# A change to a kernel

A Trainium2 kernel in raw Bass. Each change is traced through the code before it is run; then its result is given, and at the end why.

## The inputs

From the reference program:

~~~python
D_MODEL = 1024
BATCH = 1
SEQ = 256
DEPTH = 1
HEAD_DIM = 128
N_HEADS_MOBA = 8
N_HEADS_GDN = 8
MOBA_WIDTH = N_HEADS_MOBA * HEAD_DIM
GDN_WIDTH = N_HEADS_GDN * HEAD_DIM
MOBA_BLOCK = 256
MOBA_TOPK = 3
MOBA_Q_CHUNK = 32
GDN_CHUNK = 64
CONV_WIDTH = 4
ROPE_THETA = 10000.0
D_FF = -(-8 * D_MODEL // (3 * 256)) * 256
PLE_DIM = 256
EPS = 1e-6
IN_SIZES = (MOBA_WIDTH, MOBA_WIDTH, MOBA_WIDTH, 3 * GDN_WIDTH, GDN_WIDTH,
            N_HEADS_GDN, N_HEADS_GDN, D_MODEL, D_MODEL)
IN_SPLITS = tuple(int(s) for s in np.cumsum(IN_SIZES)[:-1])
IN_WIDTH = int(sum(IN_SIZES))
MEM_LEN = 256
DA_HEADS = 4
DA_QK_DIM = 64
DA_V_DIM = 2 * DA_QK_DIM
DA_WIDTH = DA_HEADS * DA_V_DIM
QK_WIDTH = DA_HEADS * 2 * DA_QK_DIM
POOL_WINDOWS = (2, 4, 8, 16)
POOL_GROUPS = len(POOL_WINDOWS)
POOL_WIDTH = D_MODEL - DA_WIDTH
POOL_GROUP_DIM = POOL_WIDTH // POOL_GROUPS
MIX_WIDTH = DA_WIDTH + POOL_WIDTH
IN_WIDTH_2 = 2 * QK_WIDTH + DA_WIDTH + POOL_WIDTH
ROPE_THETA_2 = 500000.0
def setup_inputs(seed=0):
    out = dict(first_inputs(seed))
    for name, value in second_inputs(seed + 1).items():
        if name != "x":
            out[name + "_2"] = value
    return out
def setup_inputs(seed=0):
    import zlib
    import numpy as np
    out = dict(_drawn_inputs(seed))
    spreads = {}
    factors = {'g_mix_pre_2': 4.329,
     'lambda_q1_2': 8.0,
     'lambda_k1_2': 4.389,
     'lambda_q2_2': 3.741,
     'lambda_k2_2': 2.784,
     'g_subln_2': 8.0,
     'g_mix_post_2': 5.521,
     'g_x_pre_2': 6.352,
     'g_mem_2': 4.304,
     'g_x_post_2': 19.439,
     'g_ffn_pre_2': 12.866,
     'g_ffn_post_2': 31.523}
    for name, (base, spread) in spreads.items():
        noise = np.random.default_rng([zlib.crc32(name.encode()), seed]).standard_normal(out[name].shape)
        drawn = base * np.exp(spread * noise) if base else spread * noise
        out[name] = __import__('jax').numpy.asarray(drawn.astype(out[name].dtype))
    for name, factor in factors.items():
        out[name] = (out[name] * factor).astype(out[name].dtype)
    return out
~~~

## The kernel

This version passes the check below. Parts that the changes do not touch are left out, as marked.

~~~python
from contextlib import ExitStack
import numpy as np
import concourse.bass as bass
from concourse import mybir
F32 = mybir.dt.float32
F32R = mybir.dt.float32r
I32 = mybir.dt.int32
ALU = mybir.AluOpType
ACT = mybir.ActivationFunctionType
AX = mybir.AxisListType
P = 128
SEQ = 256
NT = SEQ // P
D = 1024
KD = D // P
HD = 128
GH = 4
# ... lines 18 to 21 left out
EPS = 1e-6
# ... lines 23 to 68 left out
    def mark(self, *name):
        self.n += 1
        if name:
            self.names[name] = self.n
        return self.sem, 1
# ... lines 74 to 77 left out
    for gr in range(2):
# ... lines 79 to 109 left out
def weight_units(w):
# ... lines 111 to 113 left out
    def rows(step, m):
# ... lines 115 to 139 left out
    for step in SCHEDULE:
        if step in EMBEDDED:
# ... lines 142 to 147 left out
def build(nc, a, out, known):
# ... lines 149 to 154 left out
    for n, (step, j, _) in enumerate(UNITS):
# ... lines 156 to 175 left out
    with ctx:
# ... lines 177 to 200 left out
        def big(name, kb, shape, dt=F32):
            return place(name, shape, dt, B + int(kb * KB))
        TOKENS = [P, NT, GH, HD]
        x0 = big("x0", 0, [P, NT, D])
        z = big("z", 0, [P, NT, D])
# ... lines 206 to 221 stand in the diff
        kTa = big("kTa", 64, [P, GH, SEQ])
        pr = big("pr", 68, [P, GH, 3 * P])
        prT = big("prT", 74, [P, GH, 3 * P])
        qeT = big("qeT", 80, [P, GH, HD])
        Dm = big("Dm", 82, TOKENS)
        AT = big("AT", 86, TOKENS)
# ... lines 228 to 238 stand in the diff
        hm = big("hm", 40, [P, NT, 512])
        gA = big("gA", 44, [P, D])
        gB = big("gB", 48, [P, D])
# ... lines 242 to 279 left out
        ident, tri, ones = square(0), square(1), square(2)
# ... lines 281 to 289 left out
        def tiny(n):
            free[0] += n
            assert free[0] <= 960
            return small[:, free[0] - n:free[0]]
        def over(ap, n):
            return ap.unsqueeze(2).to_broadcast([P, ap.shape[1], n])
# ... lines 296 to 298 left out
        rv = tiny(16)
# ... lines 300 to 310 left out
        ba = tiny(32)
        dtb, alog = tiny(8), tiny(8)
        beta, g = tiny(16), tiny(16)
        tA, tB = tiny(16), tiny(16)
        ss_p = tA[:, 0:4]
        gc, eg = tiny(8), tiny(8)
# ... lines 317 to 322 stand in the diff
        ang, kk, sn, cs = tiny(16), tiny(16), tiny(16), tiny(16)
        snr, csr = kk, ang
        psc = tiny(4)
        r1, floor = tiny(8), tiny(8)
# ... lines 327 to 334 left out
        Q = [ctx.enter_context(nc.psum_tensor(f"Q{n}", [P, 512], F32)) for n in range(4)]
        diff_banks = [[Q[0], Q[1], Q[2]], [Q[3], L[0], L[2]]]
        tensor_done, scalar_done, vector_done = sem("tensor_done"), sem("scalar_done"), sem("vector_done")
# ... lines 338 to 340 left out
        PE = Done(tensor_done, known.get("pe"))
        AC = Done(scalar_done, known.get("act"))
        VE = Done(vector_done, known.get("dve"))
# ... lines 344 to 348 left out
        def fed(step, units=None):
# ... lines 350 to 364 left out
        def _(sp):
            for t in range(NT):
                sp.dma_start(x0[:, t, :], a["x"][0][t * P:(t + 1) * P, :]).then_inc(landed[f"x{t}"], 16)
            for n, (step, _, src) in enumerate(UNITS):
# ... lines 369 to 372 left out
                if n == RAW - 1:
# ... lines 374 to 377 left out
                    sp.dma_start(gnorm, row(a["gdn_norm"][0], HD)).then_inc(landed["gnorm"], 16)
# ... lines 379 to 397 left out
        def _(pe):
            mm, turn = nc.tensor.matmul, nc.tensor.transpose
# ... lines 400 to 553 left out
            def fill(step, i, ks=None):
                n = FIRST[FILLING[step][0]] + i
                f, j = next((f, n - FIRST[f]) for f in FILLING[step] if FIRST[f] <= n <= LAST[f])
                banks, free_ = inside[f]
                if j == 0:
                    for wt in free_:
                        pe.wait_ge(*wt)
                if f == ("proj_a",):
                    row_unit(f, j, yH, yL, KD)
                else:
                    column_unit(f, j, banks, ks=ks)
# ... lines 565 to 615 left out
            def keys(step, banks, between=None):
                for pair in range(2):
                    if pair and between:
                        between()
                    for k in range(KD):
# ... lines 621 to 624 left out
                        for ct in (pair, pair + 2):
                            bank = banks[ct // 2][:, (ct % 2) * SEQ:(ct % 2 + 1) * SEQ]
# ... lines 627 to 632 left out
            def turn_probs(j, bank):
# ... lines 634 to 636 left out
                last.then_inc(*PE.mark(("probs",), "probs turned", j))
# ... lines 638 to 640 left out
            def cross_turn(t):
                for half in range(2):
                    pe.wait_ge(*AC(("xq",), t, half))
                    if t == 1:
                        pe.wait_ge(*(VE(("cross",), "heads", 0) if half == 0 else AC(("cross",), "heads", 0)))
                    for i in range(4):
                        last = turn(Q[half][:, i * P:(i + 1) * P], cq[:, t, (4 * half + i) * P:(4 * half + i + 1) * P], ident)
                    last.then_inc(*PE.mark(("cross",), "turned", t, half))
            def cross_scores(t):
                step = ("cross",)
                for i in range(GH):
                    if i == 0:
                        pe.wait_ge(*VE(step, "heads", t))
                    elif i == 2:
                        pe.wait_ge(*AC(step, "heads", t))
                        pe.wait_ge(*AC(("xq",), t, 1))
                    bank = L[2 * t + i // 2][:, (i % 2) * SEQ:(i % 2 + 1) * SEQ]
# ... lines 658 to 661 left out
            def cross_probs(t):
                step = ("cross",)
                for j in range(2):
                    pe.wait_ge(*VE(step, "probs", t, j))
                    if t == 0 and j == 1:
                        pe.wait_ge(*AC(step, "heads", 1))
                    for i in range(GH):
                        last = turn(Q[2 * t + j][:, i * P:(i + 1) * P], cp[:, t, i, j * P:(j + 1) * P], ident)
                    last.then_inc(*PE.mark(step, "probs turned", t, j))
# ... lines 671 to 682 left out
            def conv(gr, part, inside_=None):
# ... lines 684 to 690 left out
                if late:
# ... lines 692 to 698 left out
                    for k in range(KD):
                        if k % 2 == 0:
                            pe.wait_ge(w_lo_there, n0 + k // 2 + 1)
                        wH, wL = unit(n0 + k // 2, 2)
                        for ct in (0, 2):
# ... lines 704 to 710 stand in the diff
                        wH, wL = unit(n0 + k // 2, 2)
                        for ct in (pair, pair + 2):
                            bank = conv_bank(gr, part, ct)
                            sH, sL = wH[:, k % 2, ct * P:(ct + 1) * P], wL[:, k % 2, ct * P:(ct + 1) * P]
                            mm(bank, sH, uH[:, k, :], start=k == 0, stop=False)
                            mm(bank, sH, uL[:, k, :], start=False, stop=False)
# ... lines 717 to 722 left out
            def first_conv():
# ... lines 724 to 736 left out
                for j in range(4):
                    wH, wL = unit(n0 + j, 2)
                    pe.wait_ge(w_lo_there, n0 + j + 1)
                    for k in (2 * j, 2 * j + 1):
                        for ct in range(4):
                            last = mm(conv_bank(0, 0, ct), wL[:, k % 2, ct * P:(ct + 1) * P], uH[:, k, :], start=False, stop=k == KD - 1)
# ... lines 743 to 749 stand in the diff
                last.then_inc(*PE.mark(step, "o", 1))
            for step in SCHEDULE:
                kind = step[0]
                if kind == "u":
# ... lines 754 to 756 left out
                    pe.wait_ge(landed["ident"], 16)
                    pe.wait_ge(landed["cwr"], 16)
                    pe.wait_ge(landed["ln0"], 16)
                    turn(L[3][:, 0:n], cwr[0:n, :], ident[0:n, 0:n]).then_inc(*PE.mark(step, "taps"))
                    warm(5)
                    for t in range(NT):
                        for j in range(4):
# ... lines 764 to 766 left out
                            if t == 1:
                                last.then_inc(*PE.mark(step, "turned", j))
# ... lines 769 to 777 left out
                elif kind == "rates":
                    pe.wait_ge(*VE(("ba",), "turned"))
# ... lines 780 to 787 left out
                elif kind == "tok":
                    gr = step[1]
                    for part in range(3):
                        for t in range(NT):
                            b = part * NT + t
                            pe.wait_ge(*AC(("conv", gr, part), "silu"))
# ... lines 794 to 800 stand in the diff
                                last = turn(Q[b % 3][:, i * P:(i + 1) * P], C[:, part * GH + i, t * P:(t + 1) * P], ident)
                            last.then_inc(*PE.mark(step, "turned", part, t))
                    fill(step, 2)
                    fill(step, 3)
                elif kind == "decay":
# ... lines 806 to 813 left out
                    for t in range(NT):
                        pe.wait_ge(*VE(("tri", gr), t))
                        mm(Q[t][:], ones, trg[:, t, :, :].rearrange("p h d -> p (h d)"), start=True, stop=True).then_inc(*PE.mark(step, "rows", t))
                    fill(step, 2)
                    fill(step, 3)
# ... lines 819 to 845 stand in the diff
                    for b in range(4):
                        part, pair = b // 2, b % 2
                        pe.wait_ge(*VE(("moba", gr, part), "rope", 1))
                        pe.wait_ge(*VE(("feat", gr), "attn", 1, 1))
# ... lines 850 to 852 left out
                        last.then_inc(*PE.mark(step, "turned", b))
                    fill(step, 0)
                    pe.wait_ge(*AC(step, "heads", 3))
# ... lines 856 to 864 left out
                    for b, j in enumerate((0, 1, 2)):
# ... lines 866 to 870 left out
                        last.then_inc(*PE.mark(step, "probs turned", b))
# ... lines 872 to 874 left out
                    for i in range(GH):
                        bank = Q[3 if i < 2 else 0]
# ... lines 877 to 883 left out
                elif kind == "inv":
# ... lines 885 to 897 left out
                    for l in range(1, LEVELS):
# ... lines 899 to 913 left out
                        last.then_inc(*PE.mark(step, "X", l))
                        if l > 1:
# ... lines 916 to 919 left out
                            last.then_inc(*PE.mark(step, "turned", l))
                        fill(step, l + 1, (0,))
                        pe.wait_ge(*VE(step, "X", l))
# ... lines 923 to 935 left out
                elif kind == "scan":
                    gr = step[1]
                    iv = ("inv", gr)
                    fill(iv, LEVELS, (1,))
                    pe.wait_ge(*AC(iv, "TT"))
# ... lines 941 to 952 stand in the diff
                    for i in range(GH):
                        last = mm(Q[0][:, i * P:(i + 1) * P], aT[:, 0, i, :], vn[:, 0, i, :], start=True, stop=True)
# ... lines 955 to 981 left out
                elif kind == "ffn":
# ... lines 983 to 992 left out
                    if c > 0:
                        prev = ("ffn", blk, c - 1)
                        pe.wait_ge(*VE(prev, "hidden", 1))
                        for j in range(2):
# ... lines 997 to 1000 left out
                            last.then_inc(*PE.mark(prev, "turned", j))
                    for j in range(half, 2 * half):
                        column_unit(step, j, [L[1], L[3]] if c < 5 else [Q[1], Q[0]], n)
                elif kind == "down":
# ... lines 1005 to 1008 left out
                    for k in range(KF - TAIL):
                        if k == 1:
# ... lines 1011 to 1014 left out
                            last.then_inc(*PE.mark(prev, "turned", 0))
# ... lines 1016 to 1110 left out
                elif kind == "cross":
                    values = ("xkv", 3)
# ... lines 1113 to 1122 left out
        def _(act):
            made = [0]
            copy, actf = nc.scalar.copy, nc.scalar.activation
# ... lines 1126 to 1172 left out
            def cross_exp(t):
                for i in range(GH):
                    n_ = t * GH + i
# ... lines 1176 to 1232 left out
            def fill(step, i):
                split_up_to(FIRST[FILLING[step][0]] + i + SPLIT)
# ... lines 1235 to 1238 left out
            for step in SCHEDULE:
# ... lines 1240 to 1244 left out
                if kind == "u":
                    act.wait_ge(*VE(step, "warm"))
                    actf(rt, rt, ACT.Square).then_inc(*AC.mark(step, "warm"))
                    for t in range(NT):
                        act.wait_ge(landed[f"x{t}"], 16)
                        actf(xn0[:, t, :], x0[:, t, :], ACT.Square, accum_out=ss[:, t:t + 1]).then_inc(*AC.mark(step, "ss", t))
# ... lines 1251 to 1258 left out
                    for j in (1, 3):
                        act.wait_ge(*PE(step, "turned", j))
# ... lines 1261 to 1264 left out
                elif kind == "rates":
# ... lines 1266 to 1268 left out
                    actf(beta.rearrange("p (t n) -> p t n", t=NT), bav[:, :, 0:8], ACT.Sigmoid).then_inc(*AC.mark(step, "beta"))
                    act.wait_ge(landed["alog"], 16)
                    actf(alog, alog, ACT.Exp).then_inc(*AC.mark(step, "alog"))
                    act.wait_ge(*VE(step, "abs"))
                    actf(Q[2][:, 0:16], Q[2][:, 0:16], ACT.Exp, scale=-1.0).then_inc(*AC.mark(step, "exp"))
# ... lines 1274 to 1278 left out
                elif kind == "decay":
                    fill(step, 0)
                    silu(step[1], 2)
                    fill(step, 1)
                    act.wait_ge(*VE(step, "gc"))
# ... lines 1284 to 1320 stand in the diff
                    _, gr, part = step
                    if part == 2:
                        act.wait_ge(*fed(step))
                        if gr == 1:
                            act.wait_ge(*PE(("att", 0), "out", 1))
                        for t in range(NT):
# ... lines 1327 to 1341 stand in the diff
                    for b in range(4):
                        act.wait_ge(*PE(step, "turned", b))
                        actf(outs[b], Q[b][:].rearrange("p (h d) -> p h d", h=2), ACT.Copy,
                             scale=float(HD) ** -0.5 if b < 2 else 1.0).then_inc(*AC.mark(step, "heads", b))
                    fill(step, 0)
                    for t in range(NT):
                        for i in range(GH):
# ... lines 1349 to 1352 left out
                            n_ = t * GH + i
                            act.wait_ge(*VE(step, "max", 1 + i // 2 if t else 0))
                            actf(p_, q_, ACT.Exp, bias=nm[:, n_:n_ + 1], accum_out=rs[:, n_:n_ + 1]).then_inc(*AC.mark(step, "exp", t, i))
                    for i in range(1, 4):
                        fill(step, i)
                    for b in range(3):
                        act.wait_ge(*PE(step, "probs turned", b))
                        copy(prT[:, :, b * P:(b + 1) * P], Q[b][:].rearrange("p (h d) -> p h d", h=GH)).then_inc(*AC.mark(step, "probs", b))
                    for b in range(2):
                        act.wait_ge(*PE(step, "out", b))
                        copy(yH[:, gr * GH + 2 * b:gr * GH + 2 * b + 2, :], Q[3 if b == 0 else 0][:].rearrange("p (h d) -> p h d", h=2)).then_inc(*AC.mark(step, "hi", b))
# ... lines 1364 to 1372 left out
                elif kind == "inv":
                    fill(step, 0)
                    diagonal = (slice(0, HALF), slice(HALF, P))
                    for t in range(NT):
                        act.wait_ge(*PE(step, "T0", t))
                        copy(T[:, t], Q[t][:, 0:GH * HALF].rearrange("p (h d) -> p h d", h=GH)).then_inc(*AC.mark(step, "T", 0, t))
                    for l in range(1, LEVELS):
                        fill(step, l)
                        if l > 1:
                            act.wait_ge(*PE(step, "turned", l))
                            bank = Q[0] if l % 2 else Q[2]
                            copy(Td[:].rearrange("p t a b d -> p (t a b d)"), bank[:]).then_inc(*AC.mark(step, "Td", l))
                    for odd, of in enumerate(diagonal):
                        turned = Q[2][of, :].rearrange("p (n b d) -> p n b d", n=NT * 2, b=2)
                        for b, d in enumerate(diagonal):
                            last = copy(TT[d, :, :, d].rearrange("p t h d -> p (t h) d")[:, odd::2], turned[:, :, b, :])
# ... lines 1389 to 1397 stand in the diff
                    copy(S[:], Q[3][:].rearrange("p (h d) -> p h d", h=GH)).then_inc(*AC.mark(step, "S"))
                    gr = step[1]
                    for t in range(NT):
                        act.wait_ge(*PE(step, "o", t))
                        ot = Q[t][:].rearrange("p (h d) -> p h d", h=GH)
                        actf(sq[t][:], ot, ACT.Square).then_inc(*AC.mark(step, "sq", t))
# ... lines 1404 to 1429 left out
                elif kind == "down":
                    prev = ("ffn", step[1], 5)
                    if step[1] == 1:
# ... lines 1433 to 1435 left out
                        for j in range(4):
                            act.wait_ge(*PE(("mem",), "turned", j))
# ... lines 1438 to 1442 left out
                        act.wait_ge(*PE(("p",), "turned"))
                        copy(pH[:], Q[3][:].rearrange("p (k n) -> p k n", k=2)).then_inc(*AC.mark(("p",), "hi"))
# ... lines 1445 to 1453 left out
                        act.wait_ge(*VE(("angles",), "lam sums"))
                        actf(lam[:, 0:2], lam[:, 0:2], ACT.Exp).then_inc(*AC.mark(("angles",), "lam"))
# ... lines 1456 to 1498 left out
                elif kind == "ffn":
# ... lines 1500 to 1515 left out
                    for c_ in todo:
# ... lines 1517 to 1527 left out
                        for j in range(2 if c_ < 5 else 1):
                            act.wait_ge(*PE(prev, "turned", j))
                            bank = Q[2 * ((c_ + 1) % 2) + j]
# ... lines 1531 to 1575 left out
                elif kind == "diff":
                    for m in range(2):
                        for t in range(NT):
                            for i in range(GH):
# ... lines 1580 to 1583 left out
                                n_ = m * 8 + t * GH + i
# ... lines 1585 to 1611 left out
                elif kind == "dnorm":
                    split_past(("xkv", 2), 3)
                    for t in range(NT):
                        act.wait_ge(*PE(step, "turned", t))
                        copy(uH[:, 0:4, t * P:(t + 1) * P], Q[1 + t][:].rearrange("p (k n) -> p k n", k=4)).then_inc(*AC.mark(step, "hi", t))
                    values_out(2, [Q[0], Q[3]])
                    split_freed(("out2",), KD - TAIL - 1)
                elif kind == "xq":
                    split_freed(step, KD - TAIL - 1)
                    def queries(t, c):
                        act.wait_ge(*(PE(step, "bank", 2 * t + c) if 2 * t + c < 3 else fed(step)))
# ... lines 1623 to 1633 left out
                elif kind == "cross":
                    values = ("xkv", 3)
# ... lines 1636 to 1650 left out
        def _(dve):
            V = nc.vector
            def v(ins, *name):
                ins.then_inc(*VE.mark(*name))
                dve.wait_ge(vector_done, VE.n)
            def vector_next(ins, *name):
                ins.then_inc(*VE.mark(*name))
                dve.wait_ge(vector_done, VE.n - 1)
            def settle():
                dve.wait_ge(vector_done, VE.n)
            def tt(out_, x_, y_, op, *name):
                v(V.tensor_tensor(out_, x_, y_, op), *name)
            def ts(out_, x_, s1, s2_, op0, op1, *name):
                if op1 is None:
                    v(V.tensor_scalar(out_, x_, s1, None, op0), *name)
                else:
                    v(V.tensor_scalar(out_, x_, s1, s2_, op0, op1), *name)
            def stt(out_, x_, s_, y_, op0, op1, *name):
                v(V.scalar_tensor_tensor(out=out_, in0=x_, scalar=s_, in1=y_, op0=op0, op1=op1), *name)
            def rsqrt(dst, src, *name, bank=None):
                n = src.shape[1]
                t_ = rt[:, 0:n]
                y = dst if bank is None else bank[:, 0:n]
                ts(y.bitcast(I32), src.bitcast(I32), -0.5, 1597463007.0, ALU.mult, ALU.add)
                for i in range(3):
                    stt(t_, src, -0.5, y, ALU.mult, ALU.mult)
                    tt(t_, t_, y, ALU.mult)
                    stt(dst if i == 2 else y, t_, 1.5, y, ALU.add, ALU.mult, *(name if i == 2 else ()))
            def rsqrt_one(dst, src, *name):
                y, t_, u_ = dst, rt[:, 0:1], rt[:, 1:2]
                ts(y.bitcast(I32), src.bitcast(I32), -0.5, ROOT_MAGIC, ALU.mult, ALU.add)
                ts(t_, y, src, y, ALU.mult, ALU.mult)
                ts(u_, t_, ROOT_CUBIC[0], t_, ALU.subtract, ALU.mult)
# ... lines 1684 to 1690 stand in the diff
                                            uH[:, 4 * half:4 * half + 4, t * P:(t + 1) * P].bitcast(F32), ALU.subtract), step, "lo", t, half)
            def lo_wide(step, dH, dL, tiles=range(4)):
                for j in tiles:
                    dve.wait_ge(*AC(step, "hi", j))
                    tt(dL[:, 2 * j:2 * j + 2, :], Q[j][:].rearrange("p (k n) -> p k n", k=2), dH[:, 2 * j:2 * j + 2, :].bitcast(F32),
                       ALU.subtract, step, "lo", j)
            def heads(bank, n=GH):
                return bank[:].rearrange("p (h d) -> p h d", h=n)
            def mixed_probs(t):
                dve.wait_ge(*AC(("probs",), "exp", 1, t, 3))
                v(V.reciprocal(ri[:, t * GH:(t + 1) * GH], rs[:, 8 + t * GH:8 + (t + 1) * GH]))
                for i in range(GH):
                    n_ = t * GH + i
                    ts(ri[:, n_:n_ + 1], ri[:, n_:n_ + 1], rs[:, n_:n_ + 1], lam[:, 2:3], ALU.mult, ALU.mult)
                for i in range(GH):
                    n_ = t * GH + i
# ... lines 1707 to 1743 left out
            def roped(step, t):
                _, gr, part = step
                if t == 0:
                    dve.wait_ge(*fed(step))
                    if gr == 1 and part == 0:
                        dve.wait_ge(*PE(("att", 0), "turned", 3))
# ... lines 1750 to 1761 left out
            for step in SCHEDULE:
                kind = step[0]
                if kind == "u":
# ... lines 1765 to 1776 left out
                    for j in range(4):
                        if j % 2:
                            dve.wait_ge(*AC(step, "hi", 2 * j + 1))
                        else:
                            dve.wait_ge(*PE(step, "turned", j))
# ... lines 1782 to 1794 left out
                    v(V.tensor_copy(baT[0:16, :], Q[0][0:16, 0:SEQ]), step, "turned")
# ... lines 1796 to 1811 left out
                elif kind == "conv":
                    _, gr, part = step
                    cwv = cw[:, 0:CONV * 24].rearrange("p (j t) -> p j t", j=CONV)
                    if part == 0 and gr == 1:
                        dve.wait_ge(*PE(("feat", 0), "kk", 1, 1))
                    for ct in range(4):
# ... lines 1818 to 1820 left out
                        dst = C[:, part * GH + ct, :]
                        ts(dst, src, cwv[:, 3, tile:tile + 1], None, ALU.mult, None)
                        for back in range(1, CONV):
                            j = CONV - 1 - back
                            name = (step, "taps done") if back == CONV - 1 and ct == 3 else ()
# ... lines 1826 to 1845 stand in the diff
                        for t in range(NT):
                            roped(step, t)
                elif kind == "tri":
# ... lines 1849 to 1852 left out
                    else:
                        dve.wait_ge(*PE(("scan", 0), "o", 1))
                    v(V.tensor_copy(Q[2][:, 0:16], g))
                    for t in range(NT):
                        tt(trg[:, t], each(tri, GH), over(gv[:, t, :], P), ALU.mult, step, t)
                elif kind == "decay":
                    gcv = gc.rearrange("p (t h) -> p t h", t=NT)
                    dve.wait_ge(*PE(step, "gc"))
                    v(V.tensor_copy(gcv, Q[3][:, 0:16].rearrange("p (t h) -> p t h", t=NT)[:, :, 0:GH]), step, "gc")
                    for t in range(NT):
# ... lines 1863 to 1898 stand in the diff
                    tt(heads(Q[0]), heads(Q[0]), each(neg_qk, GH), ALU.add)
                    v(V.tensor_reduce(nm[:, 0:GH], heads(Q[0]), AX.X, ALU.max, negate=True), step, "max", 0)
                    for pair in range(2):
                        dve.wait_ge(*PE(step, "scores", 1 + pair))
                        src = heads(Q[1 + pair], 2)
                        tt(src[:, :, P:SEQ], src[:, :, P:SEQ], each(neg_qk, 2), ALU.add)
# ... lines 1905 to 1923 left out
                elif kind == "inv":
# ... lines 1925 to 1932 left out
                    for l in range(1, LEVELS):
                        A = [Q[2], Q[3]] if l % 2 else [Q[0], Q[1]]
                        dve.wait_ge(*PE(step, "X", l))
                        if l == LEVELS - 1:
                            v(V.tensor_copy(stored(0), blocks(A[0])), step, "X", l)
# ... lines 1938 to 1941 left out
                        for odd in range(2):
                            if l == LEVELS - 1:
                                vector_next(V.tensor_scalar(TT[lower, :, :, upper].rearrange("p t h d -> p (t h) d")[:, odd::2], blocks(A[odd])[lower],
                                                            -1.0, None, ALU.mult), step, "TT", odd)
                            else:
                                T_ = T[:].rearrange("p t h d -> p (t h) d")[:, odd::2]
                                vector_next(V.tensor_tensor(T_, T_, blocks(A[odd]), ALU.subtract), step, "T", l, odd)
# ... lines 1949 to 1957 stand in the diff
                            dve.wait_ge(*AC(step, "S"))
                        v(V.tensor_reduce(soP, sq[t][:], AX.X, ALU.add), step, "sum", t)
# ... lines 1960 to 1967 stand in the diff
                    for t in range(NT):
                        for c in range(2):
                            b = 2 * t + c
                            dve.wait_ge(*(PE(step, "bank", b) if b < 3 else fed(step)))
                            gt = gs[:, t, c * 512:(c + 1) * 512]
                            vector_next(V.tensor_tensor(gt, gt, L[2 * t + c][:], ALU.mult), step, "mul", 2 * t + c)
                elif kind == "proj_b":
                    dve.wait_ge(*AC(("gb", 1)))
                    def merged(t, c):
                        b = 2 * t + c
                        dve.wait_ge(*(PE(("proj_b",), "bank", b) if b < 3 else fed(("proj_b",))))
# ... lines 1979 to 2068 left out
                elif kind == "down":
                    if step[1] == 1:
# ... lines 2071 to 2088 left out
                        pos_, ang_, kk_, sn_, cs_ = (Q[0][:, 16 * n:16 * n + m] for n, m in enumerate((NT, 16, 16, 16, 16)))
# ... lines 2090 to 2127 left out
                elif kind == "diff":
                    for m in range(2):
# ... lines 2130 to 2133 left out
                        for pair in range(2):
                            dve.wait_ge(*PE(step, "scores", m, 1 + pair))
                            src, n_ = heads(diff_banks[m][1 + pair], 2), 8 * m + GH + 2 * pair
# ... lines 2137 to 2151 left out
                        v(V.tensor_reduce(L[1][:, t * GH:(t + 1) * GH], dsq[t][:], AX.X, ALU.add), step, "sum", t)
                elif kind == "dnorm":
# ... lines 2154 to 2156 left out
                    for t in range(NT):
                        for i in range(GH):
                            n_ = t * GH + i
# ... lines 2160 to 2165 left out
                elif kind == "cross":
# ... lines 2167 to 2169 left out
                    def largest(t):
                        for pair in range(2):
                            dve.wait_ge(*PE(step, "scores", t, pair))
                            n_ = t * GH + 2 * pair
# ... lines 2174 to 2212 left out
~~~

## The check

Each version is built for the chip and then run in the instruction-level simulator with its race detector on. The run must end, and the outputs must be finite and agree with the reference within bounds. A version can fail by a data race, a semaphore race, a deadlock, NaN or inf, wrong values, a read of memory that it has not written, or a refusal by the build. The simulator fills memory that was never written with NaN and refuses most reads of bytes that still belong to an earlier tile. The race detector takes semaphore waits and drains, with what follows from them, as order. Queue order serves between TensorE's matmuls and transposes, except in the row-tile case below; on another engine it does not order a compute instruction's write after an earlier compute instruction's read, whatever the distance. It also counts as data races, when nothing orders them, two engines on one PSUM bank and 32-partition quadrant, reads included; two matmuls from different row tiles of one tiling mode into one bank and quadrant; and two Pool instructions in which different Q7 cores both read or both write the same 16 partitions, the cores being counted from each operand's start partition. A wait on an engine's compute instruction covers its earlier compute instructions. Most reads of SBUF or PSUM bytes last written under another tensor's name are refused, padding included.

## Change 1, to the kernel above

~~~diff
--- before.py
+++ after.py
@@ -206,16 +206,14 @@
         gs = big("gs", 8, [P, NT, D])
         o = big("o", 16, [P, NT, D])
         C = big("C", 24, [P, 3 * GH, SEQ])
-        kT = big("kT", 24, TOKENS)
-        kbqT = big("kbqT", 28, [P, NT, GH, 2, HD])
-        gsb = big("gsb", 24, [P, NT, D])
-        tok = big("tok", 36, [P, NT, 3, GH, HD])
+        gsb = big("gsb", 36, [P, NT, D])
+        vtok = big("vtok", 44, TOKENS)
         mtok = big("mtok", 48, [P, 3, NT, GH, HD])
         T = big("T", 60, [P, NT, GH, HALF])
         Td = big("Td", 62, [P, NT, 2, 2, HALF])
         TT = big("TT", 64, TOKENS)
         X = big("X", 68, [P, 2, NT, 2, HALF])
-        kb = big("kb", 72, TOKENS)
+        rowsE = big("rowsE", 72, [P, GH, HD])
         vn = big("vn", 76, TOKENS)
         xn0 = big("xn0", 60, [P, NT, D])
         qTa = big("qTa", 60, [P, GH, SEQ])
@@ -228,11 +226,10 @@
         aT = big("aT", 90, TOKENS)
         kbe = big("kbe", 94, [P, GH, HD])
         kdec = big("kdec", 96, [P, GH, HD])
-        qe = big("qe", 98, [P, GH, HD])
         S = big("S", 72, [P, GH, HD])
         wT = big("wT", 74, [P, GH, HD])
         sq = [big("sq0", 98, [P, GH, HD]), big("sq1", 60, [P, GH, HD])]
-        sqr = big("sqr", 94, [P, GH, HD])
+        sqr = big("sqr", 74, [P, GH, HD])
         h = big("h", 28, [P, NT, D])
         tmp = big("tmp", 36, [P, NT, D])
         sil = big("sil", 36, [P, NT, 512])
@@ -317,6 +314,7 @@
         edec = tiny(4)
         s2 = tiny(16)
         rq = tiny(16)
+        rq2, kinv, vshare, less = tiny(8), tiny(8), tiny(8), tiny(4)
         mx, nm, rs, ri = tiny(16), tiny(16), tiny(16), tiny(16)
         lam = tiny(4)
         posf = tiny(2)
@@ -704,7 +702,7 @@
                             mm(conv_bank(gr, part, ct), wL[:, k % 2, ct * P:(ct + 1) * P], uH[:, k, :], start=False, stop=k == KD - 1)
                 for pair in range(1 if late else 0, 2):
                     for k in range(KD):
-                        if pair == 0 and k == 2 and inside_:
+                        if pair == 0 and k == 3 and inside_:
                             inside_()
                         if pair == 0 and k % 2 == 0:
                             pe.wait_ge(w_lo_there, n0 + k // 2 + 1)
@@ -743,7 +741,7 @@
                     last.then_inc(w_used, 1)
             def last_outputs(gr):
                 step = ("scan", gr)
-                pe.wait_ge(*VE(step, "vn"))
+                pe.wait_ge(*VE(step, "vn", 1))
                 for i in range(GH):
                     mm(Q[1][:, i * P:(i + 1) * P], qeT[:, i, :], S[:, i, :], start=True, stop=False)
                     last = mm(Q[1][:, i * P:(i + 1) * P], aT[:, 1, i, :], vn[:, 1, i, :], start=False, stop=True)
@@ -794,7 +792,9 @@
                             if b in (0, 3):
                                 fill(step, b // 3)
                             if b >= 3:
-                                pe.wait_ge(*AC(step, "out", (b - 3) // NT, (b - 3) % NT))
+                                pe.wait_ge(*AC(step, "sq", (b - 3) // NT, (b - 3) % NT))
+                            if b == 5:
+                                pe.wait_ge(*VE(step, "kdec"))
                             elif b == 0:
                                 pe.wait_ge(*VE(("decay", gr), "decay log", 1))
                             for i in range(GH):
@@ -819,27 +819,16 @@
                 elif kind == "feat":
                     gr = step[1]
                     fill(step, 0)
-                    pe.wait_ge(*AC(("tok", gr), "out", 2, 1))
-                    lots = [("kb", 0), ("kb", 1), ("kn", 0), ("qe", 1), ("qn", 0), ("kn", 1), ("qn", 1)]
-                    src = {"kn": lambda t, i: tok[:, t, 1, i, :], "kb": lambda t, i: kb[:, t, i, :],
-                           "qn": lambda t, i: tok[:, t, 0, i, :], "qe": lambda t, i: qe[:, i, :]}
-                    for b, (what, t) in enumerate(lots):
-                        if b == 3:
-                            fill(step, 1)
-                        pe.wait_ge(*VE(step, what, t))
-                        if b >= 3:
-                            pe.wait_ge(*AC(step, "out", b - 3))
+                    fill(step, 1)
+                    pe.wait_ge(*AC(("tok", gr), "out", 1))
+                    pe.wait_ge(*VE(("tok", gr), "roots"))
+                    for t in range(NT):
                         for i in range(GH):
-                            last = turn(Q[b % 3][:, i * P:(i + 1) * P], src[what](t, i), ident)
-                        last.then_inc(*PE.mark(step, "turned", b))
-                    fill(step, 2)
-                    pe.wait_ge(*AC(step, "out", 6))
-                    for t in range(NT):
-                        for i in range(GH):
-                            last = mm(Q[2 * t + i // 2][:, (i % 2) * 256:(i % 2 + 1) * 256], kT[:, t, i, :],
-                                      kbqT[:, t, i, :, :].rearrange("p a b -> p (a b)"), start=True, stop=True)
+                            last = mm(Q[2 * t + i // 2][:, (i % 2) * 256:(i % 2 + 1) * 256], C[:, GH + i, t * P:(t + 1) * P],
+                                      C[:, i:GH + i + 1:GH, t * P:(t + 1) * P], start=True, stop=True)
                             if i % 2:
                                 last.then_inc(*PE.mark(step, "kk", t, i // 2))
+                    fill(step, 2)
                     fill(step, 3)
                 elif kind == "att":
                     gr = step[1]
@@ -941,12 +930,12 @@
                     pe.wait_ge(*VE(iv, "TT", 1))
                     for t in range(NT):
                         for i in range(GH):
-                            last = mm(Q[t][:, i * P:(i + 1) * P], TT[:, t, i, :], tok[:, t, 2, i, :], start=True, stop=True)
+                            last = mm(Q[t][:, i * P:(i + 1) * P], TT[:, t, i, :], vtok[:, t, i, :], start=True, stop=True)
                         last.then_inc(*PE.mark(step, "u", t))
                     for i in range(GH):
                         last = mm(Q[2][:, i * P:(i + 1) * P], kbe[:, i, :], TT[:, 1, i, :], start=True, stop=True)
                     last.then_inc(*PE.mark(step, "wT"))
-                    pe.wait_ge(*AC(step, "u", 0))
+                    pe.wait_ge(*VE(step, "vn", 0))
                     for i in range(GH):
                         last = mm(Q[3][:, i * P:(i + 1) * P], kdec[:, i, :], vn[:, 0, i, :], start=True, stop=True)
                     last.then_inc(*PE.mark(step, "S"))
@@ -1284,37 +1273,34 @@
                     actf(eg, gc, ACT.Exp).then_inc(*AC.mark(step, "eg"))
                     act.wait_ge(*VE(step, "glast"))
                     actf(edec, edec, ACT.Exp).then_inc(*AC.mark(step, "edec"))
+                    act.wait_ge(*PE(step, "rows", 1))
+                    actf(rowsE[:], Q[1][:].rearrange("p (h d) -> p h d", h=GH), ACT.Exp).then_inc(*AC.mark(step, "rowsE"))
                     for t in range(NT):
                         act.wait_ge(*VE(step, "decay log", t))
                         actf(Dm[:, t], Dm[:, t], ACT.Exp).then_inc(*AC.mark(step, "decay", t))
                         if t == 0:
                             fill(step, 2)
                 elif kind == "tok":
-                    def token_major(part, t):
+                    def squares(part, t):
                         act.wait_ge(*PE(step, "turned", part, t))
-                        if part == 0 and t == 0 and step[1] == 1:
-                            act.wait_ge(*PE(("scan", 0), "o", 1))
-                        copy(tok[:, t, part, :, :], Q[(part * NT + t) % 3][:].rearrange("p (h d) -> p h d", h=GH)).then_inc(*AC.mark(step, "out", part, t))
-                    def squares(part, t):
-                        act.wait_ge(*AC(step, "out", part, t))
                         if part > 0:
                             act.wait_ge(*VE(step, "sum", part - 1, t))
                         elif step[1] == 1:
                             act.wait_ge(*VE(("scan", 0), "sum", t))
-                        actf(sq[t][:], tok[:, t, part, :, :], ACT.Square).then_inc(*AC.mark(step, "sq", part, t))
-                    token_major(0, 0)
+                        src = Q[(part * NT + t) % 3][:].rearrange("p (h d) -> p h d", h=GH)
+                        actf(sq[t][:], src, ACT.Square).then_inc(*AC.mark(step, "sq", part, t))
+                    def values(t):
+                        act.wait_ge(*PE(step, "turned", 2, t))
+                        copy(vtok[:, t], Q[(2 * NT + t) % 3][:].rearrange("p (h d) -> p h d", h=GH)).then_inc(*AC.mark(step, "out", t))
+                    squares(0, 0)
                     fill(("decay", step[1]), 3)
-                    squares(0, 0)
-                    token_major(0, 1)
-                    token_major(1, 0)
                     squares(0, 1)
+                    squares(1, 0)
                     fill(step, 0)
-                    squares(1, 0)
-                    token_major(1, 1)
                     squares(1, 1)
-                    token_major(2, 0)
+                    values(0)
                     fill(step, 1)
-                    token_major(2, 1)
+                    values(1)
                     fill(step, 2)
                     fill(step, 3)
                 elif kind == "moba":
@@ -1327,15 +1313,8 @@
                             copy(mtok[:, 2, t, :, :], L[2 + t][:].rearrange("p (h d) -> p h d", h=GH)).then_inc(*AC.mark(step, "v", t))
                 elif kind == "feat":
                     gr = step[1]
-                    outs = [kbqT[:, 0, :, 0, :], kbqT[:, 1, :, 0, :], kT[:, 0], qeT[:], kbqT[:, 0, :, 1, :], kT[:, 1], kbqT[:, 1, :, 1, :]]
-                    fill(step, 0)
-                    for b in range(7):
-                        if b == 3:
-                            fill(step, 1)
-                        act.wait_ge(*PE(step, "turned", b))
-                        copy(outs[b], Q[b % 3][:].rearrange("p (h d) -> p h d", h=GH)).then_inc(*AC.mark(step, "out", b))
-                    fill(step, 2)
-                    fill(step, 3)
+                    for i in range(4):
+                        fill(step, i)
                 elif kind == "att":
                     gr = step[1]
                     outs = [qTa[:, 0:2, :], qTa[:, 2:4, :], kTa[:, 0:2, :], kTa[:, 2:4, :]]
@@ -1389,9 +1368,6 @@
                     last.then_inc(*AC.mark(step, "TT"))
                     fill(step, LEVELS)
                 elif kind == "scan":
-                    for t in range(NT):
-                        act.wait_ge(*PE(step, "u", t))
-                        copy(vn[:, t], Q[t][:].rearrange("p (h d) -> p h d", h=GH)).then_inc(*AC.mark(step, "u", t))
                     act.wait_ge(*PE(step, "wT"))
                     copy(wT[:], Q[2][:].rearrange("p (h d) -> p h d", h=GH)).then_inc(*AC.mark(step, "wT"))
                     act.wait_ge(*PE(step, "S"))
@@ -1684,7 +1660,7 @@
                 ts(y, u_, ROOT_CUBIC[1], y, ALU.add, ALU.mult)
                 ts(t_, y, src, y, ALU.mult, ALU.mult)
                 ts(y, t_, ROOT_LAST, y, ALU.subtract, ALU.mult, *name)
-            s2P, rqP, kbrP, qerP = Q[3][:, 64:80], Q[3][:, 80:96], Q[3][:, 96:104], Q[3][:, 104:108]
+            s2P = Q[3][:, 64:80]
             def lo_half(step, t, half):
                 dve.wait_ge(*AC(step, "hi", t, half))
                 vector_next(V.tensor_tensor(uL[:, 4 * half:4 * half + 4, t * P:(t + 1) * P], heads(Q[2 * t + half]),
@@ -1826,20 +1802,32 @@
                             stt(dst[:, back:SEQ], src[:, 0:SEQ - back], cwv[:, j, tile:tile + 1], dst[:, back:SEQ], ALU.mult, ALU.add, *name)
                 elif kind == "tok":
                     s2v = s2P.rearrange("p (t a h) -> p t a h", t=NT, a=2)
-                    for part in range(2):
-                        for t in range(NT):
-                            dve.wait_ge(*AC(step, "sq", part, t))
-                            v(V.tensor_reduce(s2v[:, t, part, :], sq[t][:], AX.X, ALU.add), step, "sum", part, t)
+                    gr = step[1]
+                    def sums(part, t):
+                        dve.wait_ge(*AC(step, "sq", part, t))
+                        v(V.tensor_reduce(s2v[:, t, part, :], sq[t][:], AX.X, ALU.add), step, "sum", part, t)
+                    sums(0, 0)
+                    sums(0, 1)
+                    dve.wait_ge(*PE(step, "turned", 1, 0))
+                    dve.wait_ge(*AC(("decay", gr), "edec"))
+                    tt(kdec[:], heads(Q[2]), over(edec, HD), ALU.mult, step, "kdec")
+                    sums(1, 0)
+                    dve.wait_ge(*PE(step, "turned", 1, 1))
+                    tt(kbe[:], heads(Q[0]), over(eg[:, GH:2 * GH], HD), ALU.mult)
+                    sums(1, 1)
                     ts(s2, s2P, EPS, None, ALU.add, None)
-                    rsqrt(rqP, s2, bank=Q[3])
-                    gr = step[1]
-                    rqv = rqP.rearrange("p (t a h) -> p t a h", t=NT, a=2)
-                    ts(rqv[:, :, 0, :], rqv[:, :, 0, :], float(HD) ** -0.5, None, ALU.mult, None)
+                    rsqrt(rq, s2, bank=Q[3])
+                    th = "p (t h) -> p t h"
+                    s2k = s2.rearrange("p (t a h) -> p t a h", t=NT, a=2)[:, :, 1, :]
+                    rqv = rq.rearrange("p (t a h) -> p t a h", t=NT, a=2)
                     bet = beta.rearrange("p (t n) -> p t n", t=NT)[:, :, gr * GH:(gr + 1) * GH]
                     dve.wait_ge(*AC(("rates",), "beta"))
-                    tt(kbrP.rearrange("p (t h) -> p t h", t=NT), rqv[:, :, 1, :], bet, ALU.mult)
-                    dve.wait_ge(*AC(("decay", gr), "eg"))
-                    tt(qerP, rqv[:, 1, 0, :], eg.rearrange("p (t h) -> p t h", t=NT)[:, 1, :], ALU.mult)
+                    tt(vshare.rearrange(th, t=NT), rqv[:, :, 1, :], rqv[:, :, 1, :], ALU.mult)
+                    tt(vshare.rearrange(th, t=NT), vshare.rearrange(th, t=NT), bet, ALU.mult, step, "roots")
+                    tt(kinv.rearrange(th, t=NT), s2k, rqv[:, :, 1, :], ALU.mult)
+                    ts(less, vshare[:, GH:2 * GH], -1.0, None, ALU.mult, None)
+                    ts(rqv[:, :, 0, :], rqv[:, :, 0, :], float(HD) ** -0.5, None, ALU.mult, None)
+                    tt(rq2.rearrange(th, t=NT), rqv[:, :, 0, :], rqv[:, :, 0, :], ALU.mult)
                 elif kind == "moba":
                     _, gr, part = step
                     if part < 2:
@@ -1863,36 +1851,29 @@
                         dve.wait_ge(*PE(step, "rows", t))
                         if t == 0:
                             tt(edec, heads(Q[0])[:, :, P - 1], gcv[:, 0, :], ALU.subtract, step, "glast")
+                        else:
+                            dve.wait_ge(*AC(step, "rowsE"))
                         tt(heads(Q[t]), heads(Q[t]), over(gcv[:, t, :], P), ALU.subtract)
                         tt(Dm[:, t], heads(Q[t]), each(neg_kq, GH), ALU.add, step, "decay log", t)
                 elif kind == "feat":
-                    gr = step[1]
-                    rqv = rqP.rearrange("p (t a h) -> p t a h", t=NT, a=2)
-                    dve.wait_ge(*AC(("tok", gr), "out", 2, 1))
-                    for t in range(NT):
-                        vector_next(V.tensor_tensor(kb[:, t], tok[:, t, 1], over(kbrP[:, t * GH:(t + 1) * GH], HD), ALU.mult), step, "kb", t)
-                    for t in range(NT):
-                        vector_next(V.tensor_tensor(tok[:, t, 1], tok[:, t, 1], over(rqv[:, t, 1, :], HD), ALU.mult), step, "kn", t)
-                        if t == 0:
-                            vector_next(V.tensor_tensor(qe[:], tok[:, 1, 0], over(qerP, HD), ALU.mult), step, "qe", 1)
-                        vector_next(V.tensor_tensor(tok[:, t, 0], tok[:, t, 0], over(rqv[:, t, 0, :], HD), ALU.mult), step, "qn", t)
+                    dve.wait_ge(*AC(("decay", step[1]), "rowsE"))
+                    tt(qeT[:], C[:, 0:GH, P:SEQ], rowsE[:], ALU.mult)
+                    for t in range(NT):
+                        dve.wait_ge(*AC(("tok", step[1]), "out", t))
+                        tt(vtok[:, t], vtok[:, t], over(kinv[:, t * GH:(t + 1) * GH], HD), ALU.mult)
                 elif kind == "within":
                     gr = step[1]
-                    egv = eg.rearrange("p (t h) -> p t h", t=NT)
-                    bet = beta.rearrange("p (t n) -> p t n", t=NT)[:, :, gr * GH:(gr + 1) * GH]
                     for t in range(NT):
                         dve.wait_ge(*AC(("decay", gr), "decay", t))
                         for pair in range(2):
                             dve.wait_ge(*PE(("feat", gr), "kk", t, pair))
                             kk_ = Q[2 * t + pair][:].rearrange("p (i a d) -> p i a d", i=2, a=2)
                             hs = slice(2 * pair, 2 * pair + 2)
-                            vector_next(V.tensor_tensor(AT[:, t, hs], kk_[:, :, 0, :], Dm[:, t, hs], ALU.mult))
-                            vector_next(V.tensor_tensor(aT[:, t, hs], kk_[:, :, 1, :], Dm[:, t, hs], ALU.mult), ("feat", gr), "attn", t, pair)
-                    tt(kbe[:], kb[:, 1], over(egv[:, 1, :], HD), ALU.mult)
-                    dve.wait_ge(*AC(("decay", gr), "edec"))
-                    tt(kdec[:], tok[:, 0, 1], over(edec, HD), ALU.mult)
-                    for t in range(NT):
-                        tt(tok[:, t, 2], tok[:, t, 2], over(bet[:, t, :], HD), ALU.mult)
+                            for i in range(2):
+                                n_ = t * GH + 2 * pair + i
+                                vector_next(V.scalar_tensor_tensor(out=AT[:, t, 2 * pair + i], in0=kk_[:, i, 1, :], scalar=vshare[:, n_:n_ + 1],
+                                                                   in1=Dm[:, t, 2 * pair + i], op0=ALU.mult, op1=ALU.mult))
+                            vector_next(V.tensor_tensor(aT[:, t, hs], kk_[:, :, 0, :], Dm[:, t, hs], ALU.mult), ("feat", gr), "attn", t, pair)
                 elif kind == "att":
                     gr = step[1]
                     dve.wait_ge(*PE(step, "scores", 0))
@@ -1949,9 +1930,13 @@
                 elif kind == "scan":
                     gr = step[1]
                     soP = Q[3][:, 64:64 + GH]
-                    dve.wait_ge(*AC(step, "u", 1))
+                    for t in range(NT):
+                        dve.wait_ge(*PE(step, "u", t))
+                        tt(vn[:, t], heads(Q[t]), over(vshare[:, t * GH:(t + 1) * GH], HD), ALU.mult, *((step, "vn", 0) if t == 0 else ()))
                     dve.wait_ge(*PE(step, "wS"))
-                    tt(vn[:, 1], vn[:, 1], heads(Q[2]), ALU.subtract, step, "vn")
+                    for i in range(GH):
+                        vector_next(V.scalar_tensor_tensor(out=vn[:, 1, i], in0=Q[2][:, i * P:(i + 1) * P], scalar=less[:, i:i + 1],
+                                                           in1=vn[:, 1, i], op0=ALU.mult, op1=ALU.add), *((step, "vn", 1) if i == GH - 1 else ()))
                     for t in range(NT):
                         dve.wait_ge(*AC(step, "sq", t))
                         if t == 0:
@@ -1960,8 +1945,11 @@
                         if t == 0:
                             dve.wait_ge(landed["gnorm"], 16)
                             dve.wait_ge(*AC(("z", gr)))
-                        ts(rv[:, 0:GH], soP, 1.0 / HD, EPS, ALU.mult, ALU.add)
-                        rsqrt(r1[:, t * GH:(t + 1) * GH], rv[:, 0:GH], bank=Q[3])
+                        tt(rv[:, 0:GH], soP, rq2[:, t * GH:(t + 1) * GH], ALU.mult)
+                        ts(rv[:, 0:GH], rv[:, 0:GH], 1.0 / HD, EPS, ALU.mult, ALU.add)
+                        rt_ = r1[:, t * GH:(t + 1) * GH]
+                        rsqrt(rt_, rv[:, 0:GH], bank=Q[3])
+                        tt(rt_, rt_, rq.rearrange("p (t a h) -> p t a h", t=NT, a=2)[:, t, 0, :], ALU.mult)
                         gated(t, gr, heads(Q[t]))
                 elif kind == "proj_a":
                     dve.wait_ge(*AC(("ga", 1)))
~~~

### Trace

1. Hunks in order.
- Memory map: kT, kbqT, tok, kb and qe go. gsb moves to 36 KB, vtok is new at 44, rowsE new at 72, and sqr moves from 94 to 74.
- Tinies: rq2, kinv, vshare (8 each) and less (4) are added.
- PE conv: inside_ is called at k == 3.
- last_outputs: waits for VE "vn", 1.
- PE tok: banks Q[b % 3] are released by AC "sq", and for b == 5 also by VE "kdec".
- PE feat: the transposes go; the kk products read C directly into Q[0..3].
- PE scan: uses vtok and waits VE "vn", 0.
- ACT decay: adds rowsE from Q[1]. ACT tok: squares read PSUM, values go to vtok. ACT feat: only fills. ACT scan: the u copies go.
- DVE tok: sums, plus kdec read from Q[2] and kbe read from Q[0], then the roots. DVE decay: waits rowsE. DVE feat: qeT, vtok. DVE within: scaled AT. DVE scan: vn from Q[t], rq2 in the norm.

2. Map. C is [P, 12, 256] fp32, 12 KB, so 24 to 36. gsb is [P, 2, 1024], 8 KB, 36 to 44; vtok is 4 KB, 44 to 48; mtok starts at 48. No overlap among these. rowsE is 2 KB, 72 to 74, the same bytes as S. For gr = 1, rowsE is written after PE "rows", and those rows need VE "tri", which follows `dve.wait_ge(*PE(("scan", 0), "o", 1))`. That covers the last read of S by `last_outputs(0)`. rowsE is written whole under its own name before DVE feat reads it, with `dve.wait_ge(*AC(("decay", step[1]), "rowsE"))`. Closed.

3. Does rowsE clash with DVE on Q[1]? ACT reads Q[1] after PE "rows", 1. DVE touches Q[0] for t = 0, and for t = 1 first meets `dve.wait_ge(*AC(step, "rowsE"))`. Two readers or writers of Q[1] are thus ordered, and the wait closes it.

4. PE tok. b = 0 writes Q[0] (part 0, t 0), b = 1 Q[1] (0, 1), b = 2 Q[2] (1, 0), b = 3 Q[0] (1, 1), b = 4 Q[1] (2, 0), b = 5 Q[2] (2, 1). Reuse: b = 3 waits sq(0,0), b = 4 waits sq(0,1), b = 5 waits sq(1,0) and "kdec". The `elif b == 0` now hangs on `if b == 5`, and b = 0 still reaches it. Writes after reads are ordered on these banks.

5. Which engines read Q[2] after "turned", 1, 0? Two do. ACT runs `squares(1, 0)`, whose src is `Q[(part * NT + t) % 3]` = Q[2]. DVE runs `tt(kdec[:], heads(Q[2]), over(edec, HD), ALU.mult, step, "kdec")`. Is one ordered before the other?
- ACT waits before squares(1,0): `PE(step, "turned", 1, 0)`, and `VE(step, "sum", part - 1, t)` = sum(0,0). Before it on ACT stands squares(0,1); no fill lies between.
- DVE before kdec: sums(0,0), sums(0,1), which waits sq(0,1), then PE turned(1,0), then AC decay "edec".
The ACT side needs DVE only as far as sum(0,0); kdec comes two DVE instructions later. The DVE side needs ACT only as far as sq(0,1) and edec; sq(1,0) is the next ACT instruction after sq(0,1). So neither precedes the other. DVE's first wait on sq(1,0) is in `sums(1, 0)`, after kdec.

6. Can a hidden order exist? The helper `squares` is printed whole, and DVE tok is printed whole. PE turned(1,0) precedes both reads, so it cannot order them. Nothing ACT does before squares(1,0) can depend on kdec without an unseen wait, and the printed sequence from sq(0,1) to squares(1,0) has none.

7. Same question for Q[0] after "turned", 1, 1. ACT `squares(1, 1)` waits PE turned(1,1) and VE sum(0,1). DVE `tt(kbe[:], heads(Q[0]), ...)` waits PE turned(1,1) and follows sums(1,0), hence sq(1,0). Between sq(1,0) and squares(1,1) ACT has only `fill(step, 0)`, whose body is partly left out; no printed wait there names kbe. kbe and squares(1,1) are likewise unordered: a second instance.

8. Does read against read matter? The Trainium skill's PSUM page says two engines on one bank and quadrant at once collide, with ScalarE-read against VectorE-read included, and colliding readers get wrong data. The check states that it counts reads. Both accesses cover all 128 partitions, so every quadrant is shared. The finding stands.

9. Remaining places. kk in feat writes Q[0] to Q[3] after AC "out", 1 and VE "roots"; roots follow kbe and the last use of Q[3] by rsqrt. Closed. In `C[:, i:GH + i + 1:GH, ...]` the middle index takes i and i + 4, so a = 0 is q and a = 1 is k; within uses a = 1 for AT and a = 0 for aT, consistent. The moving operand is 3-D against a 256-column output; the counts agree, and the Trainium skill does not say whether the builder wants equal ranks.

10. Scan. u for t = 0 and t = 1 goes to Q[0] and Q[1], and DVE reads each after PE "u", t. PE rewrites Q[0] with aT by vn[:, 0], after `pe.wait_ge(*VE(step, "vn", 0))`; Q[1] is rewritten after "vn", 1. Each new stt has one PSUM tensor input, which is legal. The wS lines are left out and are not judged.

11. tok for gr = 1: sq waits VE scan 0 "sum", t; kdec and kbe are rewritten by DVE after scan 0, whose "wS" wait covers PE's earlier reads of them. Closed.

12. Weighing. The Q[2] pair, squares(1,0) on ScalarE against kdec on VectorE, is unordered on every schedule, and it is met already at tok of gr = 0. The Q[0] pair follows. No earlier fault was found in the printed lines, and the rank question in step 9 is only a possibility. The forecast is a PSUM bank conflict reported as a data race.

Verdict before the run: it fails with a data race (chance of passing: 7 in 100).

### Result

The version failed with a data race.

~~~text
PsumBankConflict: PSUM bank conflict (core 0): DVE READ(Q2) and the earlier Activation READ(Q2) both use PSUM bank 6, partitions 0-31, and nothing orders them: the earlier instruction is Activation instruction #50 and engine DVE is only synchronized with Activation instructions through #49.
Prior Instruction I-7471 : ACT Activation wait:S[vector_done]>=109 out=[dt.float32@sq0_87_set:[[512, 128], [1, 512]]] in=[dt.float32@Q2_set:[[512, 128], [1, 512]], 0, 1, 0] func=ActivationFunctionType.Square  update:S[scalar_done]++1
Current Instruction I-9188 : DVE TensorTensor wait:S[scalar_done]>=19 out=[dt.float32@kdec_84_set:[[512, 128], [1, 512]]] in=[dt.float32@Q2_set:[[512, 128], [1, 512]], dt.float32@small_55_set+666:[[960, 128], [1, 4], [0, 128]]] op=AluOpType.mult  update:S[vector_done]++1
~~~

## Trying a fix

Step 5 found it: Activation #50 is `squares(1, 0)` on Q2, and the DVE TensorTensor into kdec waits only for `scalar_done` 19, being synchronized through #49. It needs AC "sq", 1, 0. Step 7's kbe read of Q[0] has the same slip and needs AC "sq", 1, 1.

~~~diff
--- before.py
+++ after.py
@@ -1810,8 +1810,10 @@
                     sums(0, 1)
                     dve.wait_ge(*PE(step, "turned", 1, 0))
+                    dve.wait_ge(*AC(step, "sq", 1, 0))
                     dve.wait_ge(*AC(("decay", gr), "edec"))
                     tt(kdec[:], heads(Q[2]), over(edec, HD), ALU.mult, step, "kdec")
                     sums(1, 0)
                     dve.wait_ge(*PE(step, "turned", 1, 1))
+                    dve.wait_ge(*AC(step, "sq", 1, 1))
                     tt(kbe[:], heads(Q[0]), over(eg[:, GH:2 * GH], HD), ALU.mult)
                     sums(1, 1)
~~~

Each new wait puts the ScalarE read of the bank before the VectorE read. No printed cycle arises: the two squares wait only for sum(0,0) and sum(0,1), both earlier on VectorE, and `sums` already waits for the same squares. No count or space changes. The remaining risk is a fault that the first stop hid, most likely in left-out users of the moved gsb, vtok or sqr, or in the kk operand's shape. Chance of passing: 77 in 100.

The patched version passed the check.

The patched version passed, though it was not run on a chip. The run bears out the Q[2] repair. The Q[0] wait was not tested alone, so the run does not prove it needed. The try's sentence that the squares "wait only for sum(0,0) and sum(0,1)" is false: both also meet `act.wait_ge(*PE(step, "turned", part, t))`. The patch cures the fault and gives up the overlap of the two reads of each bank.

## Why change 1 failed

The deciding rule is in the check: two engines on one PSUM bank and quadrant need an order, reads included. Before the change ScalarE alone read what the "tok" step's transposes left in these banks, copying it into `tok`, and VectorE formed `kdec` and `kbe` from SBUF. After it `squares(1, 0)` and the `kdec` product both read Q[2], and no wait orders them.

A run on a chip could go wrong: the Trainium skill's PSUM page reports that an overlapping ScalarE read and VectorE read raise the collision error and mostly return wrong data. This kernel on a chip: not run.

The trace in hindsight. The forecast of the trace was right. Steps 5 and 8 decided it and hold: step 5 compared the waits on both engines, and step 8 showed that two reads count.

Step 7's second pair is not in the message. The patched version orders it as well, so no run tells whether it would have been reported. Step 7 rested partly on the left-out `fill` body.

Step 9's doubt about unequal operand ranks is settled, since the patched version keeps that matmul and passes. Step 10 left wS unjudged; the patched version passes with it.

To carry over. When a change drops an SBUF copy so that ScalarE and VectorE both read a PSUM bank directly, check that, wherever they share a 32-partition quadrant, one engine's read is ordered after the other's, by a wait of its own or through other waits. A shared wait on the TensorE producer does not order the two readers against each other.
